# A change to a kernel

A Trainium2 kernel in Tile. Each change is traced through the code before it is run; then its result is given, and at the end why.

## The inputs

From the reference program:

~~~python
D_MODEL = 1024
BATCH = 1
SEQ = 512
DEPTH = 1
CONV_DIM = 512
CONV_WIDTH = 31
GLA_HEADS = 4
GLA_DK = 128
GLA_DV = 256
GLA_LOWRANK = 16
GLA_TAU = 16.0
GLA_CHUNK = 64
QK_DIM = GLA_HEADS * GLA_DK
V_DIM = GLA_HEADS * GLA_DV
N_BRANCH = 2
N_GROUPS = 4
EXPERTS_PER_GROUP = 8
N_EXPERTS = N_GROUPS * EXPERTS_PER_GROUP
TOP_K = 2
D_EXPERT = 512
EPS = 1e-6
N_MOD = 6
IN_SIZES = (2 * CONV_DIM, QK_DIM, QK_DIM, V_DIM, V_DIM, GLA_LOWRANK, N_BRANCH * D_MODEL)
IN_DIM = 2 * CONV_DIM + 2 * QK_DIM + 2 * V_DIM + GLA_LOWRANK + N_BRANCH * D_MODEL
kernel_name = "hybrid_conv_gla_hmoe_adaln_block"
_drawn_inputs = setup_inputs
def setup_inputs(seed: int = 0) -> dict:
    key = jax.random.key(seed)
    ks = jax.random.split(key, 32)
    f32 = jnp.float32
    L, D = DEPTH, D_MODEL
    def nrm(k, shape, scale):
        return jax.random.normal(k, shape, f32) * scale
    def gain(k, shape):
        return 1.0 + 0.05 * jax.random.normal(k, shape, f32)
    return {
        "x": jax.random.normal(ks[0], (BATCH, SEQ, D), f32),
        "c": jax.random.normal(ks[1], (BATCH, D), f32),
        "w_ada": nrm(ks[2], (L, D, N_MOD * D), 0.5 * D ** -0.5),
        "b_ada": nrm(ks[3], (L, N_MOD * D), 0.02),
        "g_norm1": gain(ks[4], (L, D)),
        "w_in": nrm(ks[5], (L, D, IN_DIM), D ** -0.5),
        "w_dw": nrm(ks[6], (L, CONV_WIDTH, 1, CONV_DIM), CONV_WIDTH ** -0.5),
        "b_dw": nrm(ks[7], (L, CONV_DIM), 0.02),
        "g_conv_ln": gain(ks[8], (L, CONV_DIM)),
        "b_conv_ln": nrm(ks[9], (L, CONV_DIM), 0.02),
        "w_conv_pw": nrm(ks[10], (L, CONV_DIM, D), CONV_DIM ** -0.5),
        "b_conv_pw": nrm(ks[11], (L, D), 0.02),
        "w_a2": nrm(ks[12], (L, GLA_LOWRANK, QK_DIM), GLA_LOWRANK ** -0.5),
        "b_a2": nrm(ks[13], (L, QK_DIM), 0.02),
        "g_gla_norm": gain(ks[14], (L, V_DIM)),
        "w_gla_o": nrm(ks[15], (L, V_DIM, D), V_DIM ** -0.5),
        "w_out": nrm(ks[16], (L, D, D), D ** -0.5),
        "g_norm2": gain(ks[17], (L, D)),
        "w_router_g": nrm(ks[18], (L, D, N_GROUPS), D ** -0.5),
        "b_router_g": nrm(ks[19], (L, N_GROUPS), 0.01),
        "w_router_e": nrm(ks[20], (L, D, N_EXPERTS), D ** -0.5),
        "b_router_e": nrm(ks[21], (L, N_EXPERTS), 0.01),
        "w1": nrm(ks[22], (L, N_EXPERTS, D, D_EXPERT), D ** -0.5),
        "w3": nrm(ks[23], (L, N_EXPERTS, D, D_EXPERT), D ** -0.5),
        "w2": nrm(ks[24], (L, N_EXPERTS, D_EXPERT, D), D_EXPERT ** -0.5),
        "w_ada_f": nrm(ks[25], (D, 2 * D), 0.5 * D ** -0.5),
        "b_ada_f": nrm(ks[26], (2 * D,), 0.02),
        "g_final": gain(ks[27], (D,)),
    }
def setup_inputs(seed=0):
    import zlib
    import numpy as np
    out = dict(_drawn_inputs(seed))
    spreads = {}
    factors = {'b_ada': 3.148,
     'g_norm1': 4.174,
     'b_dw': 8.0,
     'g_conv_ln': 6.823,
     'b_conv_ln': 23.778,
     'b_conv_pw': 23.677,
     'b_a2': 8.0,
     'g_gla_norm': 7.477,
     'g_norm2': 3.353,
     'b_router_g': 8.0,
     'b_router_e': 31.064}
    for name, (base, spread) in spreads.items():
        noise = np.random.default_rng([zlib.crc32(name.encode()), seed]).standard_normal(out[name].shape)
        drawn = base * np.exp(spread * noise) if base else spread * noise
        out[name] = __import__('jax').numpy.asarray(drawn.astype(out[name].dtype))
    for name, factor in factors.items():
        out[name] = (out[name] * factor).astype(out[name].dtype)
    return out
~~~

## The kernel

This version passes the check below. Parts that the changes do not touch are left out, as marked.

~~~python
from contextlib import ExitStack
import concourse.bass as bass
import concourse.tile as tile
from concourse import mybir
from concourse._compat import with_exitstack
from concourse.masks import make_identity
F32 = mybir.dt.float32
F32R = mybir.dt.float32r
BF16 = mybir.dt.bfloat16
I32 = mybir.dt.int32
U32 = mybir.dt.uint32
AF = mybir.ActivationFunctionType
ALU = mybir.AluOpType
PSUM = bass.MemoryType.PSUM
P = 128
S = 512
D = 1024
ND = D // P
NT = S // P
CONV = 512
NC = CONV // P
WID = 31
H = 4
DK = 128
DV = 256
RANK = 16
TAU = 16.0
NG = 4
EPG = 8
NE = NG * EPG
NR = NG + NE
NP = NE // 2
DE = 512
CAP = 64
EPS = 1e-6
QSCALE = DK ** -0.5
BIG = 3.0e38
OFF_Q = 2 * CONV
OFF_K = OFF_Q + H * DK
OFF_V = OFF_K + H * DK
OFF_R = OFF_V + H * DV
OFF_A1 = OFF_R + H * DV
OFF_G = OFF_A1 + RANK
CW = 256
LO_EVERY = 2
BEHIND = 150
@with_exitstack
def kernel_body(ctx: ExitStack, tc: tile.TileContext, a, dbg=None):
    nc = tc.nc
    V, A, G, T, SY = nc.vector, nc.scalar, nc.gpsimd, nc.tensor, nc.sync
    def tt(out, in0, in1, op):
        V.tensor_tensor(out, in0, in1, op=op)
    def stt(out, in0, scalar, in1, op0, op1):
        V.scalar_tensor_tensor(out, in0, scalar, in1, op0=op0, op1=op1)
    def split(src, hi, lo):
        A.copy(hi, src)
        tt(lo, src, hi.bitcast(F32), ALU.subtract)
    cp = ctx.enter_context(tc.tile_pool(name="cp", bufs=1))
    ps = ctx.enter_context(tc.tile_pool(name="ps", bufs=1, space=PSUM))
    ctx.enter_context(tc.manual_schedule(engines={mybir.EngineType.SP}))
    plo_stack, pa_stack = ExitStack(), ExitStack()
    plo = plo_stack.enter_context(tc.tile_pool(name="plo", bufs=1))
    pa = pa_stack.enter_context(tc.tile_pool(name="pa", bufs=1))
    LOW = {"raw": (4, D), "raw8": (2, 2 * D), "hi": (2, D), "lo": (3, D), "zy": (9, 512), "yc": (8, 512), "v": (4, D), "qk": (8, 512), "tmp": (4, 512), "acc": (2, D)}
    HIGH = {"sr": (4, D), "b": (4, 512), "dd": (2, 512), "mm": (2, 512), "attn": (2, 512),
            "eb": (1, 512), "kd": (1, 512), "kt": (1, 512)}
    def tl(tag, name, shape=None, dt=F32):
        n, w = LOW.get(tag) or HIGH[tag]
        return (plo if tag in LOW else pa).tile([P, w] if shape is None else list(shape), dt, tag=tag, bufs=n, name=name)
    def bank(tag, name):
        n = {"mm": 3, "bg": 1, "tr": 2, "g": 2}[tag]
        return ps.tile([P, 512], F32, tag=tag, bufs=n, name=name)
    rows0 = pa.tile([8, P], F32, tag="rows", bufs=3, name="rows0")
    rows1 = pa.tile([24, P], F32, tag="rows", bufs=3, name="rows1")
    w_ada = a["w_ada"][0].rearrange("(k p) f -> p k f", p=P)
    w_in = a["w_in"][0].rearrange("(k p) f -> p k f", p=P)
    xin, adaw, wst = {}, {}, {}
    def load_x(t):
        xin[t] = tl("v", f"x{t}")
        SY.dma_start(xin[t], a["x"][0, t * P:(t + 1) * P, :])
    def load_ada(j):
        if j % 2 == 0 or j == ND - 1:
            whole = tl("raw8", f"adaw{j}", (P, ND, 2, P))
            adaw[j, 0], adaw[j, 1] = whole[:, 0:4], whole[:, 4:8]
        else:
            adaw[j, 0], adaw[j, 1] = (tl("raw", f"adaw{j}_{h}", (P, 4, 2, P)) for h in range(2))
        for h in range(2):
            for g in range(2):
                SY.dma_start(adaw[j, h][:, :, g, :], w_ada[:, 4 * h:4 * h + 4, g * D + j * P:g * D + (j + 1) * P])
    def load_w(j):
        wst[j] = tl("zy", f"wst{j}", (P, 2, CW))
        SY.dma_start(wst[j], w_in[:, j, 0:2 * CONV].rearrange("p (g f) -> p g f", g=2)[:, :, 0:CW])
# ... lines 93 to 99 left out
    wa1 = pa.tile([P, ND, RANK], F32, name="wa1")
# ... lines 101 to 107 left out
    rows2 = pa.tile([WID * NC, P], F32, tag="rows", bufs=3, name="rows2")
    rows3 = pa.tile([28, P], F32, tag="rows", bufs=3, name="rows3")
    rows4 = pa.tile([24, P], F32, tag="rows", bufs=3, name="rows4")
    def load_rows():
        SY.dma_start(wa2[0:RANK, :], a["w_a2"][0])
        SY.dma_start(wa2[32:33, :], a["b_a2"])
        SY.dma_start(rows2, a["w_dw"][0].rearrange("w o (t p) -> (w o t) p", p=P))
        SY.dma_start(rows3[0:4, :], a["b_dw"][0].rearrange("(k p) -> k p", p=P))
        SY.dma_start(rows3[4:8, :], a["g_conv_ln"][0].rearrange("(k p) -> k p", p=P))
        SY.dma_start(rows3[8:12, :], a["b_conv_ln"][0].rearrange("(k p) -> k p", p=P))
        SY.dma_start(rows3[12:20, :], a["b_conv_pw"][0].rearrange("(k p) -> k p", p=P))
        SY.dma_start(rows3[20:28, :], a["g_gla_norm"][0].rearrange("(k p) -> k p", p=P))
        SY.dma_start(rows4[0:16, :], a["b_ada"][0, 3 * D:5 * D].rearrange("(k p) -> k p", p=P))
        SY.dma_start(rows4[16:24, :], a["g_norm2"][0].rearrange("(k p) -> k p", p=P))
    ident = cp.tile([P, P], F32, name="ident")
    make_identity(nc, ident)
    fold = cp.tile([P, NR], F32, name="fold")
    tt(fold, ident[:, 0:NR], ident[:, 64:64 + NR], ALU.add)
    epsc = cp.tile([P, 1], F32, name="epsc")
    V.memset(epsc, EPS)
    tri = pa.tile([P, P], F32, name="tri")
    G.memset(tri, 1.0 / TAU)
    G.affine_select(tri, tri, [[1, P]], ALU.is_ge, 0.0, base=0, channel_multiplier=-1)
    ones = cp.tile([P, P], F32, name="ones")
    V.memset(ones, 1.0)
    onesc = plo.tile([P, P], F32, name="onesc")
    V.memset(onesc, 1.0 / CONV)
    strict = cp.tile([P, P], BF16, name="strict")
    G.memset(strict, 1.0)
    G.affine_select(strict, strict, [[1, P]], ALU.is_gt, 0.0, base=0, channel_multiplier=-1)
    onesb = cp.tile([P, P], BF16, name="onesb")
# ... lines 139 to 141 left out
    G.iota(ii, [[1, P]], base=0, channel_multiplier=0)
    G.iota(jj, [[0, P]], base=0, channel_multiplier=1)
    iota128 = cp.tile([P, P], F32, name="iota128")
    V.tensor_scalar(iota128, ii, 1.0, None, op0=ALU.add)
# ... lines 146 to 149 left out
    G.affine_select(xf, xf, [[1, P]], ALU.is_gt, 0.0, base=0, channel_multiplier=-1)
    grp = cp.tile([P, NE], F32, name="grp")
    for q in range(NG):
        V.memset(grp[:, q * EPG:(q + 1) * EPG], float(q + NG))
    halves = cp.tile([P, NE], F32, name="halves")
    V.memset(halves[:, 0:NP], 1.0)
    V.memset(halves[:, NP:NE], float(CAP + 1))
    lvs = cp.tile([P, 8], F32, name="lvs")
# ... lines 158 to 160 left out
    for l in range(7):
        masks[l] = pa.tile([P, P], U32, name=f"mask{l}")
        V.tensor_scalar(masks[l], xf, float(1 << l), None, op0=ALU.is_ge)
    pt = bank("tr", "pt_c0")
    T.transpose(pt[:, 0:ND], rows0, ident[0:ND, 0:ND])
    cact = cp.tile([P, ND], F32, name="cact")
    A.activation(cact, pt[:, 0:ND], AF.Silu)
    cols1 = pa.tile([P, 24], F32, name="cols1")
    pt = bank("tr", "pt_c1")
    T.transpose(pt[:, 0:24], rows1, ident[0:24, 0:24])
    V.tensor_copy(cols1, pt[:, 0:24])
    g1b = pa.tile([P, ND], F32, name="g1b")
    stt(g1b, cols1[:, 8:16], 1.0, cols1[:, 16:24], ALU.add, ALU.mult)
    ssx = pa.tile([P, NT], F32, name="ssx")
    rx = pa.tile([P, NT], F32, name="rx")
    for t in range(NT):
        junk = tl("sr", f"junk{t}")
        A.activation(junk, xin[t], AF.Square, accum_out=ssx[:, t:t + 1])
    A.activation(rx, ssx, AF.Sqrt, bias=epsc, scale=1.0 / D)
# ... lines 180 to 185 left out
    uhi = cp.tile([P, ND, S], F32R, tag="U", bufs=2, name="uhi")
    ulo = cp.tile([P, ND, S], F32R, tag="U", bufs=2, name="ulo")
# ... lines 188 to 195 left out
    G.tensor_tensor(wa1l, wa1p, wa1h.bitcast(F32), op=ALU.subtract)
    def passes(mm, o, ahi, alo, bhi, blo, first, last):
        mm(o, ahi, bhi, start=first, stop=False)
        mm(o, ahi, blo, start=False, stop=False)
        mm(o, alo, bhi, start=False, stop=last)
    def modulation(j):
# ... lines 202 to 210 left out
        px = bank("tr", f"px{j}")
        for t in range(NT):
            T.transpose(px[:, t * P:(t + 1) * P], xin[t][:, j * P:(j + 1) * P], ident)
        pc = bank("g", f"pc{j}")
        for g in range(2):
            T.matmul(pc[:, g:g + 1], ac[:, g * P:(g + 1) * P], ones[:, 0:1], start=True, stop=True)
        ab = pa.tile([P, 2], F32, tag="ab", bufs=2, name=f"ab{j}")
# ... lines 218 to 221 left out
        A.activation(uf, px, AF.Identity, bias=ab[:, 0:1], scale=ab[:, 1:2])
# ... lines 223 to 233 left out
        G.tensor_tensor(wlo, wst[j], whi.bitcast(F32), op=ALU.subtract)
# ... lines 235 to 243 left out
    background, rate = [], [0]
    turn, lo_v = [0], [2]
    def low_part(lo, raw, hi):
        turn[0] += 1
        (V if turn[0] % LO_EVERY < lo_v[0] else G).tensor_tensor(lo, raw, hi.bitcast(F32), op=ALU.subtract)
    chain = [None]
    NOSYNC = mybir.DependencyInfo(mybir.DependencyClass.NoSync, mybir.DependencyReason.DATA)
    raw_ins = lambda ins: getattr(ins, "ins", ins)
    def after(ins, other):
        tc.add_manual_dep(raw_ins(ins), raw_ins(other).name, NOSYNC, reason="order")
    class stream:
        def __init__(self):
            self.first = True
        def mm(self, *args, **kw):
            ins = T.matmul(*args, **kw)
            if self.first and chain[0] is not None:
                after(ins, chain[0])
            self.first = False
            self.last = ins
        def end(self):
            chain[0] = self.last
    def piece(src, name):
        shape = list(src.shape)
        raw = tl("raw", "raw" + name, shape)
# ... lines 268 to 278 left out
    def feature_tile(w, f, uh, ul, evac, name):
        n = w.shape[1]
        so = stream()
        hi, lo = piece(w[:, :, f * P:(f + 1) * P], f"{name}{f}")
        o = bank("mm", f"fm{name}{f}")
        for k in range(n):
            passes(so.mm, o, hi[:, k, :], lo[:, k, :], uh(k), ul(k), k == 0, k == n - 1)
        so.end()
        evac(o)
    def feature_major(off, evac):
        for i in range(CW // P):
            feature_tile(w_in[:, :, off:off + CW], i, lambda k: uhi[:, k, :], lambda k: ulo[:, k, :],
                         lambda o, i=i: evac(i, o), f"w{off}_")
# ... lines 292 to 306 left out
    cols2 = pa.tile([P, WID * NC], F32, name="cols2")
    pt = bank("tr", "pt_c2")
    T.transpose(pt[:, 0:WID * NC], rows2, ident[0:WID * NC, 0:WID * NC])
    V.tensor_scalar(cols2, pt[:, 0:WID * NC], 0.5, None, op0=ALU.mult)
    cols3 = plo.tile([P, 28], F32, name="cols3")
    pt = bank("tr", "pt_c3")
    T.transpose(pt[:, 0:28], rows3, ident[0:28, 0:28])
    V.tensor_copy(cols3, pt[:, 0:28])
    cols4 = plo.tile([P, 24], F32, name="cols4")
    pt = bank("tr", "pt_c4")
    T.transpose(pt[:, 0:24], rows4, ident[0:24, 0:24])
    V.tensor_copy(cols4, pt[:, 0:24])
    gq = plo.tile([P, ND], F32, name="gq")
    V.tensor_scalar(gq, cols3[:, 20:28], 0.25, None, op0=ALU.mult)
    bpwh = plo.tile([P, ND], F32, name="bpwh")
# ... lines 322 to 324 left out
    def conv_taps(ct):
        wc = lambda w: cols2[:, w * NC + ct:w * NC + ct + 1]
        V.tensor_scalar(y[ct], z[ct], wc(WID - 1), cols3[:, ct:ct + 1], op0=ALU.mult, op1=ALU.add)
        for w in range(WID - 2, -1, -1):
            s = WID - 1 - w
            stt(y[ct][:, s:], z[ct][:, 0:S - s], wc(w), y[ct][:, s:], ALU.mult, ALU.add)
    def gate(ct, pz, pg):
        sg = tl("tmp", f"sg{ct}")
        A.activation(sg, pg, AF.Tanh, scale=0.5)
        stt(z[ct], sg, 1.0, pz, ALU.add, ALU.mult)
    gate(0, acc0[0], acc0[2])
    gate(1, acc0[1], acc0[3])
    held, gate_of = {}, [None]
# ... lines 338 to 369 left out
    def ev_q(base):
        def ev(i, o):
            for t in range(NT):
                A.activation(qb[t][:, base + i, :], o[:, t * P:(t + 1) * P], AF.Copy, scale=QSCALE)
        return ev
    def ev_k(base):
        def ev(i, o):
            for t in range(NT):
                A.copy(kb[t][:, base + i, :], o[:, t * P:(t + 1) * P])
        return ev
# ... lines 380 to 387 left out
        at = tl("attn", f"attn{t}", (P, H, P))
# ... lines 389 to 393 left out
        bf = b.rearrange("p h i -> p (h i)")
# ... lines 395 to 416 left out
        def ev_v(q, o, c=c):
            for g in range(2):
                A.copy(vt[2 * q + g][:, c * CW:(c + 1) * CW], o[:, g, :])
# ... lines 420 to 422 left out
    s1 = tl("yc", "csum")
# ... lines 424 to 426 left out
    T.matmul(pmean, onesc, s1, start=True, stop=True)
# ... lines 428 to 436 left out
    T.matmul(pvar, onesc, s2, start=True, stop=True)
    rstd = tl("yc", "rstd")
    A.activation(rstd, pvar, AF.Sqrt, bias=epsc)
# ... lines 440 to 443 left out
        A.activation(y[ct], y[ct], AF.Silu, bias=cols3[:, 8 + ct:9 + ct], scale=cols3[:, 4 + ct:5 + ct])
# ... lines 445 to 448 left out
        def ev_r(q, o, c=c):
            th = tl("tmp", f"th{c}_{q}", (P, 2, CW))
            gate_of[0] = A.activation(th, o, AF.Tanh, scale=0.5)
            for g in range(2):
                stt(sr[2 * q + g][:, c * CW:(c + 1) * CW], th[:, g, :], 1.0, o[:, g, :], ALU.add, ALU.mult)
        token_major(OFF_R + c * CW, ev_r)
    st = pa.tile([P, H, DV], F32, name="st")
    so = pa.tile([P, NT, H], F32, name="so")
    def block(t):
        b = held["b", t]
        at = attn[t]
# ... lines 460 to 469 left out
        if t + 1 < NT:
# ... lines 471 to 479 left out
            el = pa.tile([P, H], F32, tag="el", bufs=1, name=f"el{t}")
# ... lines 481 to 500 left out
    A.activation(so, so, AF.Sqrt, bias=epsc, scale=1.0 / DV)
# ... lines 502 to 507 left out
    for k in range(ND):
# ... lines 509 to 513 left out
        pt = bank("tr", f"pot{k}")
        for t in range(NT):
            T.transpose(pt[:, t * P:(t + 1) * P], sr[t][:, k * P:(k + 1) * P], ident)
        A.activation(oh[k][0], pt, AF.Copy, scale=gq[:, k:k + 1])
        stt(oh[k][1], pt, gq[:, k:k + 1], oh[k][0].bitcast(F32), ALU.mult, ALU.subtract)
    pa_stack.close()
    pr = ctx.enter_context(tc.tile_pool(name="pr", bufs=1, side="right", reuse_waits="tile"))
    ga2r, bfr, afr = (pr.tile([P, D], F32, name=n) for n in ("ga2r", "bfr", "afr"))
    SLOTS = {"rows": 1, "wo0": 2, "wo1": 2}
    def big(tag, name, shape, dt=F32):
        return pr.tile(list(shape), dt, tag=tag, bufs=SLOTS[tag], name=name)
    plate = []
    def late(tag, name, n=1, shape=(P, 512), dt=F32):
        return plate[0].tile(list(shape), dt, tag=tag, bufs=n, name=name)
    ga1r = big("rows", "ga1r", (P, D))
    w_o = a["w_out"][0].rearrange("(k p) f -> p k f", p=P)
    wo = {}
    def load_wo(c, k4):
        for i in range(2):
            k = 4 * k4 + 2 * i
            raw = late("woraw", f"woraw{c}{k}", 2, (P, 2, 512)) if c else tl("raw", f"woraw{c}{k}", (P, 2, 512))
            (SY if c else A).dma_start(raw, w_o[:, k:k + 2, c * 512:(c + 1) * 512])
            w = big(f"wo{i}", f"wo{c}{k4}{i}", (P, 2, 2, 512), F32R)
            A.copy(w[:, 0], raw)
            low_part(w[:, 1], raw, w[:, 0])
            for e in range(2):
                wo[c, k + e] = w[:, 0, e], w[:, 1, e]
    w_af = a["w_ada_f"].rearrange("(k p) f -> p k f", p=P)
    held_acc = {}
    last_gate = gate_of[0]
    def ada_sums(src, col, name):
        def step(k2):
            if k2 == 0:
                held_acc[name] = tl("acc", f"acc_{name}")
            acc = held_acc[name]
            w = tl("raw8", f"aw_{name}{k2}", (P, 2, D))
            after(A.dma_start(w, src[:, 2 * k2:2 * k2 + 2, col:col + D]), last_gate)
            for e in range(2):
                k = 2 * k2 + e
                if k == 0:
                    V.tensor_scalar(acc, w[:, e], cact[:, 0:1], None, op0=ALU.mult)
                else:
                    stt(acc, w[:, e], cact[:, k:k + 1], acc, ALU.mult, ALU.add)
        return [lambda k=k: step(k) for k in range(ND // 2)]
    def ada_col(out, col, bias, gain, name):
        def finish():
            acc = held_acc[name]
            o = bank("bg", f"pr_{name}")
            with tc.high_priority():
                for k in range(ND):
                    T.matmul(o[:, k:k + 1], acc[:, k * P:(k + 1) * P], ones[:, 0:1], start=True, stop=True)
                tt(out, o[:, 0:ND], bias, ALU.add)
                if gain is not None:
                    stt(out, out, 1.0, gain, ALU.add, ALU.mult)
        return ada_sums(w_ada, col, name) + [finish]
    def ada_row(out, src, col, bias, gain, name):
        def finish():
            acc = held_acc[name]
            bt = tl("tmp", f"bias_{name}", (P, D // 2))
            for i in range(2):
                A.dma_start(bt[32 * i:32 * i + 1, :], bias[:, i * 512:(i + 1) * 512])
                tt(acc[0:1, i * 512:(i + 1) * 512], acc[0:1, i * 512:(i + 1) * 512], bt[32 * i:32 * i + 1, :], ALU.add)
            if gain is not None:
                A.dma_start(out, gain.partition_broadcast(P).rearrange("p o e -> p (o e)"))
            for i in range(2):
                cs = slice(i * 512, (i + 1) * 512)
                o = bank("bg", f"pr_{name}{i}")
                with tc.high_priority():
                    T.matmul(o, ones, acc[:, cs], start=True, stop=True)
                if gain is None:
                    A.copy(out[:, cs], o)
                else:
                    stt(out[:, cs], o, 1.0, out[:, cs], ALU.add, ALU.mult)
        return ada_sums(src, col, name) + [finish]
    a2c = cp.tile([P, ND], F32, name="a2c")
    b2c = cp.tile([P, ND], F32, name="b2c")
    b_ada = lambda g: a["b_ada"][0:1, g * D:(g + 1) * D]
    b_af = a["b_ada_f"].rearrange("(o f) -> o f", o=1)
    background += ada_col(a2c, 4 * D, cols4[:, 8:16], cols4[:, 16:24], "a2")
    background += ada_col(b2c, 3 * D, cols4[:, 0:8], None, "b2")
    background += ada_row(ga1r, w_ada, 2 * D, b_ada(2), None, "ga1")
    background += ada_row(ga2r, w_ada, 5 * D, b_ada(5), None, "ga2")
    background += ada_row(bfr, w_af, 0, b_af[:, 0:D], None, "bf")
    background += ada_row(afr, w_af, D, b_af[:, D:2 * D], a["g_final"].rearrange("(o f) -> o f", o=1), "af")
    background += [lambda k4=k4: load_wo(0, k4) for k4 in range(2)]
    yc = []
    for c in range(4):
        def ev_g0(i, o, c=c):
            yc.append(tl("yc", f"yc{2 * c + i}"))
            A.activation(yc[-1], o, AF.Tanh, scale=0.5)
# ... lines 604 to 622 left out
        def ev_g1(i, o, c=c):
            th1.append(tl("zy", f"th1_{2 * c + i}"))
            A.activation(th1[-1], o, AF.Tanh, scale=0.5)
        feature_major(OFF_G + D + c * CW, ev_g1)
    w_go = a["w_gla_o"][0].rearrange("(k p) f -> p k f", p=P)
    mhi = cp.tile([P, ND, S], F32R, tag="U", bufs=2, name="mhi")
    mlo = cp.tile([P, ND, S], F32R, tag="U", bufs=2, name="mlo")
    def ev_m(f):
        def ev(o):
            stt(th1[f], th1[f], 1.0, o, ALU.add, ALU.mult)
            tt(yc[f], yc[f], th1[f], ALU.add)
            split(yc[f], mhi[:, f, :], mlo[:, f, :])
        return ev
# ... lines 636 to 641 left out
    pb = ctx.enter_context(tc.tile_pool(name="pb", bufs=1, reuse_waits="tile"))
    hx = pb.tile([P, NT, D], F32, name="hx")
    ohs = pb.tile([P, NT, NE], BF16, name="ohs")
    comb = pb.tile([P, NT, NE], F32, name="comb")
    posf = pb.tile([P, NT, NE], F32, name="posf")
    sp = pb.tile([P, NT, NP], F32, name="sp")
    wp = pb.tile([P, NT, NP], F32, name="wp")
    ss2 = pb.tile([P, NT, 2], F32, name="ss2")
    r2 = pb.tile([P, NT], F32, name="r2")
    gm = pb.tile([P, NT, 8], F32, name="gm")
    em = pb.tile([P, NT, 8], F32, name="em")
    first = pb.tile([P, NT, NE], F32, name="first")
    second = pb.tile([P, NT, NE], F32, name="second")
    lgs = pb.tile([P, NT, NG + NR], F32, name="lgs")
    sel0 = pb.tile([P, NT, 2 * P], F32R, name="sel0")
    NW = 10
    pslab = ctx.enter_context(tc.tile_pool(name="pslab", bufs=1, reuse_waits="tile"))
    plate_stack = ExitStack()
    plate.append(plate_stack.enter_context(tc.tile_pool(name="plate", bufs=1, reuse_waits="tile")))
    for k4 in range(2):
# ... lines 662 to 669 left out
    for t in range(NT):
        SY.dma_start(hx[:, t, :], a["x"][0, t * P:(t + 1) * P, :])
    wra = late("wra", "wra", 1, (P, ND, 64))
    wrb = late("wrb", "wrb", 1, (P, NR, ND))
    const = late("const", "const", 1, (P, NR))
    def router_constants():
        tt(wra, wr, a2c.unsqueeze(2).to_broadcast([P, ND, 64]), ALU.mult)
        tt(wrb.rearrange("p e k -> p k e"), wr[:, :, 0:NR], b2c.unsqueeze(2).to_broadcast([P, ND, NR]), ALU.mult)
        V.tensor_reduce(const, wrb, mybir.AxisListType.X, ALU.add)
        pl = bank("g", "plgb")
        T.matmul(pl[:, 0:NR], ones, const, start=True, stop=True)
        tt(const, pl[:, 0:NR], br, ALU.add)
    half_logits, banks = {}, {}
    def logits_half(row, c, name):
        pt = bank("tr", f"pu{name}{c}")
# ... lines 685 to 696 left out
    def logits(name):
        pl = banks[name][:, P:P + NR]
        for c in range(2):
            T.matmul(pl, half_logits[name, c], fold, start=(c == 0), stop=(c == 1))
        return pl
    def out_pass(o, t, c, k):
        us = slice(t * P, (t + 1) * P)
        passes(T.matmul, o, mhi[:, k, us], mlo[:, k, us], wo[c, k][0], wo[c, k][1], k == 0, k == ND - 1)
    def out_half(o, t, c):
        cs = slice(c * 512, (c + 1) * 512)
        tmp = late("tmp", f"wot{t}_{c}", 3)
        tt(tmp, o, ga1r[:, cs], ALU.mult)
        (G if c == 0 else V).tensor_tensor(hx[:, t, cs], hx[:, t, cs], tmp, op=ALU.add)
        junk = late("tmp", f"sq2_{t}_{c}", 3)
        A.activation(junk, hx[:, t, cs], AF.Square, accum_out=ss2[:, t, c:c + 1])
        logits_half(hx[:, t, cs], c, f"t{t}")
    def small(n, w, name, dt=F32):
        return late("r_" + n, f"r_{n}{name}", 2, (P, w), dt)
# ... lines 715 to 725 left out
        V.max(out=gm[:, t, :], in_=lg[:, 0:2 * NG])
        gi = sm("gi", 8, U32)
        V.max_index(out=gi, in_max=gm[:, t, :], in_values=lg[:, 0:2 * NG])
# ... lines 729 to 731 left out
        V.tensor_scalar(mk, grp, gf, None, op0=ALU.is_equal)
        V.copy_predicated(lm, mk, lg[:, 2 * NG:2 * NG + NE])
        V.max(out=em[:, t, :], in_=lm)
        ei = sm("ei", 8, U32)
        V.max_index(out=ei, in_max=em[:, t, :], in_values=lm)
# ... lines 737 to 755 left out
    def split_row(t):
        us = slice(t * P, (t + 1) * P)
        for c in range(2):
            row = hx[:, t, c * 512:(c + 1) * 512].rearrange("p (k i) -> p k i", k=4)
            hi = mhi[:, 4 * c:4 * c + 4, us]
            A.activation(hi, row, AF.Copy, scale=r2[:, t:t + 1])
            stt(mlo[:, 4 * c:4 * c + 4, us], row, r2[:, t:t + 1], hi.bitcast(F32), ALU.mult, ALU.subtract)
    def token_weights(t, last):
        sm = lambda n, w: pb.tile([P, w], F32, tag="w_" + n, bufs=2, name=f"w_{n}{t}")
        ng = sm("ng", 1)
        V.tensor_scalar(ng, gm[:, t, 0:1], -1.0, None, op0=ALU.mult)
        eg = sm("eg", NG)
        sg = sm("sg", 1)
        exp = A.activation(eg, lgs[:, t, NG:2 * NG], AF.Exp, bias=ng, accum_out=sg)
        after(exp, last)
        dv = sm("dv", 1)
        tt(dv, em[:, t, 1:2], em[:, t, 0:1], ALU.subtract)
        ed = sm("ed", 1)
        after(A.activation(ed, dv, AF.Exp), last)
        den = sm("den", 1)
        stt(den, ed, 1.0, sg, ALU.add, ALU.mult)
        w0 = sm("w0", 1)
        V.reciprocal(w0, den)
        w1 = sm("w1", 1)
        tt(w1, w0, ed, ALU.mult)
        V.tensor_scalar(comb[:, t, :], first[:, t, :], w0, None, op0=ALU.mult)
        stt(comb[:, t, :], second[:, t, :], w1, comb[:, t, :], ALU.mult, ALU.add)
        tt(wp[:, t, :], comb[:, t, 0:NP], comb[:, t, NP:NE], ALU.add)
# ... lines 784 to 801 left out
    mx = pb.tile([P, 1], F32, name="mx")
    V.tensor_reduce(mx, pcn[:, 0:NE], mybir.AxisListType.X, ALU.max)
    lv = pb.tile([P, 8], F32, name="lv")
    V.tensor_scalar(lv, lvs, mx, None, op0=ALU.is_lt)
    nl = pb.tile([P, 1], F32, name="nl")
    V.tensor_reduce(nl, lv, mybir.AxisListType.X, ALU.add)
    nli = pb.tile([P, 1], I32, name="nli")
    V.tensor_copy(nli, nl)
    plate_stack.close()
    px = ctx.enter_context(tc.tile_pool(name="px", bufs=1, reuse_waits="tile"))
    base = pb.tile([P, 1], F32, name="base")
    V.memset(base, 0.0)
    def slots(name):
        d = px.tile([P, NT, NE], F32, tag="s_d", name="s_d" + name)
        V.tensor_scalar(d, posf, base, None, op0=ALU.subtract)
        ok = px.tile([P, NT, NE], F32, tag="s_ok", name="s_ok" + name)
        V.tensor_scalar(ok, d, 0.0, None, op0=ALU.is_ge)
        tt(ok, ok, ohs, ALU.mult)
        lt = px.tile([P, NT, NE], F32, tag="s_lt", name="s_lt" + name)
        V.tensor_scalar(lt, d, float(CAP), None, op0=ALU.is_lt)
        tt(ok, ok, lt, ALU.mult)
        tt(d, d, halves.unsqueeze(1).to_broadcast([P, NT, NE]), ALU.add)
        tt(d, d, ok, ALU.mult)
        tt(sp, d[:, :, 0:NP], d[:, :, NP:NE], ALU.max)
    WORK = {"out": (2, 1024), "back": (3, 512), "wsl": (4, 1), "s1": (2, 512), "ht": (2, 512), "o": (2, 512)}
    def wk(tag, name, shape, dt=F32):
        return px.tile(list(shape), dt, tag=tag, bufs=WORK[tag][0], name=name)
    order = ["slab"] * NW + ["wo0"] * 2 + ["wo1"] * 2
    ring = ["slab"] * NW + ["wo0"] * 2
    count = [0]
    def half_slab(shape, name):
        i = count[0]
        count[0] += 1
        tag = order[i] if i < len(order) else ring[(i - len(order)) % len(ring)]
        if tag == "slab":
            return pslab.tile(list(shape), F32, tag="slab", bufs=NW, name=name)
        return big(tag, name, shape)
    def loads(wts, name):
        todo = []
        for m in ("w1", "w3"):
            todo += [((m, e, i), wts(m, e)[:, 4 * i:4 * i + 4, :]) for e in range(2) for i in range(2)]
        todo += [(("w2", e, i), wts("w2", e)[:, :, i * 512:(i + 1) * 512]) for i in range(2) for e in range(2)]
        got = {}
        def step(key, src):
            got[key] = half_slab(src.shape, f"{name}{key[0]}{key[1]}{key[2]}")
            SY.dma_start(got[key], src)
        return got, [lambda key=key, src=src: step(key, src) for key, src in todo]
    def experts(n, cols, wts, name, early=False, one_by_one=False):
        NSL = n * P
        sel2 = sel0
        for t in range(0 if early else NT):
            for q in range(n):
# ... lines 854 to 856 left out
        def gather(o, kk, t):
            for k2 in range(2):
                k = 2 * kk + k2
                us = slice(t * P, (t + 1) * P)
                for u in (mhi, mlo):
                    T.matmul(o[:, k2 * 256:k2 * 256 + NSL], u[:, k, us], sel2[:, t, 0:NSL],
                             start=(t == 0 and k2 == 0 and u is mhi), stop=(t == NT - 1 and k2 == 1 and u is mlo))
# ... lines 864 to 882 left out
        if early:
            for t in range(NT):
                token_weights(t, last)
        back, ws, res = [], [], []
        for q in range(n):
            pw = bank("g", f"pw{name}{q}")
            for t in range(NT):
                T.matmul(pw[:, 0:1], sel2[:, t, q * P:(q + 1) * P].bitcast(F32), cols(q)[1][:, t], start=(t == 0), stop=(t == NT - 1))
            w = wk("wsl", f"wsl{name}{q}", [P, 1])
            V.tensor_copy(w, pw[:, 0:1])
            ws.append(w)
            pt = bank("tr", f"pbk{name}{q}")
            for t in range(NT):
                T.transpose(pt[:, t * P:(t + 1) * P], sel2[:, t, q * P:(q + 1) * P].bitcast(F32), ident)
# ... lines 897 to 899 left out
        for q in range(n):
            w = wts(q)
            for m, wn in (("a", "w1"), ("b", "w3")):
# ... lines 903 to 907 left out
                if m == "a":
                    s1 = wk("s1", f"s1{name}{q}", [P, DE])
                    A.activation(s1, o, AF.Silu)
                else:
                    tt(s1, s1, o, ALU.mult)
            pt = bank("tr", f"pht{name}{q}")
            for f in range(4):
                T.transpose(pt[:, f * P:(f + 1) * P], s1[:, f * P:(f + 1) * P], ident)
            ht = wk("ht", f"ht{name}{q}", [P, 4, P])
            A.copy(ht.rearrange("p f s -> p (f s)"), pt)
            ohl = big("wo1", f"ohl{name}{q}", [P, 2, D], F32R)
            for c in range(2):
                o = bank("mm", f"po{name}{q}{c}")
                cs = slice(c * 512, (c + 1) * 512)
                for f in range(4):
                    for e in range(2):
                        T.matmul(o[64 * e:64 * e + 64, :], ht[:, f, 64 * e:64 * e + 64], w["w2", e, c][:, f, :],
                                 start=(f == 0), stop=(f == 3), tile_position=(0, 64 * e))
                ob = wk("o", f"o{name}{q}{c}", [P, 512])
                stt(ob, o, ws[q], ga2r[:, cs], ALU.mult, ALU.mult)
                split(ob, ohl[:, 0, cs], ohl[:, 1, cs])
            res.append(ohl)
            if one_by_one or q == n - 1:
                qs = [q] if one_by_one else list(range(n))
                for c in range(2):
                    for t in range(NT):
                        o = bank("mm", f"pc{name}{t}{c}{q}")
                        cs = slice(c * 512, (c + 1) * 512)
                        for z in qs:
                            for i in range(2):
                                T.matmul(o, back[z][:, t * P:(t + 1) * P], res[z][:, i, cs],
                                         start=(z == qs[0] and i == 0), stop=(z == qs[-1] and i == 1))
                        tt(hx[:, t, cs], hx[:, t, cs], o, ALU.add)
    pair_weights = lambda p: (lambda m, e: a[m][0, p + NP * e].rearrange("(k p) f -> p k f", p=P))
    gots, todo = zip(*[loads(pair_weights(p), f"p{p}_") for p in range(NP)])
    todo = [step for steps in todo for step in steps]
    def weights(p):
        while todo and count[0] < 12 * (p + 1) + 2:
            todo.pop(0)()
        return gots[p]
    for g in range(NP // 2):
        experts(2, lambda q: (sp[:, :, 2 * g + q:2 * g + q + 1], wp[:, :, 2 * g + q:2 * g + q + 1]),
                lambda q: weights(2 * g + q), f"g{g}_", g == 0, g == NP // 2 - 1)
    more = nc.values_load(nli[0:1, 0:1], min_val=0, max_val=7)
    with tc.For_i(0, more):
        V.tensor_scalar(base, base, float(CAP), None, op0=ALU.add)
        slots("m")
        with tc.For_i(0, NP) as p:
            spc = px.tile([P, NT, 1], F32, tag="spc", name="spc")
            V.tensor_copy(spc, sp[:, :, bass.ds(p, 1)])
            wpc = px.tile([P, NT, 1], F32, tag="wpc", name="wpc")
            V.tensor_copy(wpc, wp[:, :, bass.ds(p, 1)])
            got, steps = loads(lambda m, e: a[m][0, bass.ds(p + NP * e, 1)].rearrange("e (k p) f -> p (e k) f", p=P), "m_")
            for step in steps:
                step()
            experts(1, lambda q: (spc, wpc), lambda q: got, "m_")
    ss3 = pb.tile([P, NT, 2], F32, name="ss3")
    r3 = pb.tile([P, NT], F32, name="r3")
    for t in range(NT):
        o = wk("out", f"out{t}", (P, D))
        for c in range(2):
            cs = slice(c * 512, (c + 1) * 512)
            A.activation(o[:, cs], hx[:, t, cs], AF.Square, accum_out=ss3[:, t, c:c + 1])
        tt(r3[:, t:t + 1], ss3[:, t, 0:1], ss3[:, t, 1:2], ALU.add)
        A.activation(r3[:, t:t + 1], r3[:, t:t + 1], AF.Sqrt, bias=epsc, scale=1.0 / D)
        V.reciprocal(r3[:, t:t + 1], r3[:, t:t + 1])
        for c in range(2):
            cs = slice(c * 512, (c + 1) * 512)
            stt(o[:, cs], hx[:, t, cs], r3[:, t:t + 1], afr[:, cs], ALU.mult, ALU.mult)
            (V if c == 0 else G).tensor_tensor(o[:, cs], o[:, cs], bfr[:, cs], op=ALU.add)
        SY.dma_start(a["out"][0, t * P:(t + 1) * P, :], o)
_INS = ["x", "c", "w_ada", "b_ada", "g_norm1", "w_in", "w_dw", "b_dw", "g_conv_ln", "b_conv_ln",
# ... lines 980 to 982 left out
def kernel(**inputs):
# ... lines 984 to 988 left out
    for name in _INS:
        v = np.ascontiguousarray(inputs[name])
        arrays[f"in_{name}"] = v
        aps[name] = nc.dram_tensor(f"in_{name}", v.shape, mybir.dt.from_np(v.dtype), kind="ExternalInput").ap()
    aps["out"] = nc.dram_tensor("out_0", (1, S, D), F32, kind="ExternalOutput").ap()
    with tile.TileContext(nc) as tc:
# ... lines 995 to 998 left out
~~~

## The check

Each version is built for the chip and then run in the instruction-level simulator with its race detector on. The run must end, and the outputs must be finite and agree with the reference within bounds. A version can fail by a data race, a semaphore race, a deadlock, NaN or inf, wrong values, a read of memory that it has not written, or a refusal by the build. The simulator fills memory that was never written with NaN and refuses most reads of bytes that still belong to an earlier tile. Tile gives a tile its slot at its first write; tiles of one tag take their slots in the order in which the code first writes them, while other ready work may be reordered; a deadlock over slots is found when the kernel is built.

## Change 1, to the kernel above

~~~diff
--- before.py
+++ after.py
@@ -107,6 +107,7 @@
     V.memset(wa2, 0.0)
     rows2 = pa.tile([WID * NC, P], F32, tag="rows", bufs=3, name="rows2")
     rows3 = pa.tile([28, P], F32, tag="rows", bufs=3, name="rows3")
+    rows5 = pa.tile([24, P], F32, tag="rows", bufs=3, name="rows5")
     rows4 = pa.tile([24, P], F32, tag="rows", bufs=3, name="rows4")
     def load_rows():
         SY.dma_start(wa2[0:RANK, :], a["w_a2"][0])
@@ -118,6 +119,8 @@
         SY.dma_start(rows3[12:20, :], a["b_conv_pw"][0].rearrange("(k p) -> k p", p=P))
         SY.dma_start(rows3[20:28, :], a["g_gla_norm"][0].rearrange("(k p) -> k p", p=P))
         SY.dma_start(rows4[0:16, :], a["b_ada"][0, 3 * D:5 * D].rearrange("(k p) -> k p", p=P))
+        SY.dma_start(rows5[0:16, :], a["b_ada_f"].rearrange("(k p) -> k p", p=P))
+        SY.dma_start(rows5[16:24, :], a["g_final"].rearrange("(k p) -> k p", p=P))
         SY.dma_start(rows4[16:24, :], a["g_norm2"][0].rearrange("(k p) -> k p", p=P))
     ident = cp.tile([P, P], F32, name="ident")
     make_identity(nc, ident)
@@ -316,6 +319,10 @@
     pt = bank("tr", "pt_c4")
     T.transpose(pt[:, 0:24], rows4, ident[0:24, 0:24])
     V.tensor_copy(cols4, pt[:, 0:24])
+    cols5 = plo.tile([P, 24], F32, name="cols5")
+    pt = bank("tr", "pt_c5")
+    T.transpose(pt[:, 0:24], rows5, ident[0:24, 0:24])
+    V.tensor_copy(cols5, pt[:, 0:24])
     gq = plo.tile([P, ND], F32, name="gq")
     V.tensor_scalar(gq, cols3[:, 20:28], 0.25, None, op0=ALU.mult)
     bpwh = plo.tile([P, ND], F32, name="bpwh")
@@ -518,7 +525,7 @@
         stt(oh[k][1], pt, gq[:, k:k + 1], oh[k][0].bitcast(F32), ALU.mult, ALU.subtract)
     pa_stack.close()
     pr = ctx.enter_context(tc.tile_pool(name="pr", bufs=1, side="right", reuse_waits="tile"))
-    ga2r, bfr, afr = (pr.tile([P, D], F32, name=n) for n in ("ga2r", "bfr", "afr"))
+    ga2r = pr.tile([P, D], F32, name="ga2r")
     SLOTS = {"rows": 1, "wo0": 2, "wo1": 2}
     def big(tag, name, shape, dt=F32):
         return pr.tile(list(shape), dt, tag=tag, bufs=SLOTS[tag], name=name)
@@ -530,14 +537,16 @@
     wo = {}
     def load_wo(c, k4):
         for i in range(2):
-            k = 4 * k4 + 2 * i
-            raw = late("woraw", f"woraw{c}{k}", 2, (P, 2, 512)) if c else tl("raw", f"woraw{c}{k}", (P, 2, 512))
-            (SY if c else A).dma_start(raw, w_o[:, k:k + 2, c * 512:(c + 1) * 512])
             w = big(f"wo{i}", f"wo{c}{k4}{i}", (P, 2, 2, 512), F32R)
-            A.copy(w[:, 0], raw)
-            low_part(w[:, 1], raw, w[:, 0])
-            for e in range(2):
-                wo[c, k + e] = w[:, 0, e], w[:, 1, e]
+            n = 1 if c else 2
+            for e in range(0, 2, n):
+                k = 4 * k4 + 2 * i + e
+                raw = late("woraw", f"woraw{c}{k}", 2, (P, n, 512)) if c else tl("raw", f"woraw{c}{k}", (P, n, 512))
+                (SY if c else A).dma_start(raw, w_o[:, k:k + n, c * 512:(c + 1) * 512])
+                A.copy(w[:, 0, e:e + n], raw)
+                low_part(w[:, 1, e:e + n], raw, w[:, 0, e:e + n])
+                for m in range(n):
+                    wo[c, k + m] = w[:, 0, e + m], w[:, 1, e + m]
     w_af = a["w_ada_f"].rearrange("(k p) f -> p k f", p=P)
     held_acc = {}
     last_gate = gate_of[0]
@@ -555,7 +564,7 @@
                 else:
                     stt(acc, w[:, e], cact[:, k:k + 1], acc, ALU.mult, ALU.add)
         return [lambda k=k: step(k) for k in range(ND // 2)]
-    def ada_col(out, col, bias, gain, name):
+    def ada_col(out, col, bias, gain, name, src=w_ada):
         def finish():
             acc = held_acc[name]
             o = bank("bg", f"pr_{name}")
@@ -565,7 +574,7 @@
                 tt(out, o[:, 0:ND], bias, ALU.add)
                 if gain is not None:
                     stt(out, out, 1.0, gain, ALU.add, ALU.mult)
-        return ada_sums(w_ada, col, name) + [finish]
+        return ada_sums(src, col, name) + [finish]
     def ada_row(out, src, col, bias, gain, name):
         def finish():
             acc = held_acc[name]
@@ -585,16 +594,14 @@
                 else:
                     stt(out[:, cs], o, 1.0, out[:, cs], ALU.add, ALU.mult)
         return ada_sums(src, col, name) + [finish]
-    a2c = cp.tile([P, ND], F32, name="a2c")
-    b2c = cp.tile([P, ND], F32, name="b2c")
+    a2c, b2c, afc, bfc = (cp.tile([P, ND], F32, name=n) for n in ("a2c", "b2c", "afc", "bfc"))
     b_ada = lambda g: a["b_ada"][0:1, g * D:(g + 1) * D]
-    b_af = a["b_ada_f"].rearrange("(o f) -> o f", o=1)
     background += ada_col(a2c, 4 * D, cols4[:, 8:16], cols4[:, 16:24], "a2")
     background += ada_col(b2c, 3 * D, cols4[:, 0:8], None, "b2")
     background += ada_row(ga1r, w_ada, 2 * D, b_ada(2), None, "ga1")
     background += ada_row(ga2r, w_ada, 5 * D, b_ada(5), None, "ga2")
-    background += ada_row(bfr, w_af, 0, b_af[:, 0:D], None, "bf")
-    background += ada_row(afr, w_af, D, b_af[:, D:2 * D], a["g_final"].rearrange("(o f) -> o f", o=1), "af")
+    background += ada_col(bfc, 0, cols5[:, 0:8], None, "bf", w_af)
+    background += ada_col(afc, D, cols5[:, 8:16], cols5[:, 16:24], "af", w_af)
     background += [lambda k4=k4: load_wo(0, k4) for k4 in range(2)]
     yc = []
     for c in range(4):
@@ -654,7 +661,7 @@
     second = pb.tile([P, NT, NE], F32, name="second")
     lgs = pb.tile([P, NT, NG + NR], F32, name="lgs")
     sel0 = pb.tile([P, NT, 2 * P], F32R, name="sel0")
-    NW = 10
+    NW = 12
     pslab = ctx.enter_context(tc.tile_pool(name="pslab", bufs=1, reuse_waits="tile"))
     plate_stack = ExitStack()
     plate.append(plate_stack.enter_context(tc.tile_pool(name="plate", bufs=1, reuse_waits="tile")))
@@ -670,7 +677,7 @@
     for t in range(NT):
         SY.dma_start(hx[:, t, :], a["x"][0, t * P:(t + 1) * P, :])
     wra = late("wra", "wra", 1, (P, ND, 64))
-    wrb = late("wrb", "wrb", 1, (P, NR, ND))
+    wrb = late("tmp", "wrb", 3, (P, NR, ND))
     const = late("const", "const", 1, (P, NR))
     def router_constants():
         tt(wra, wr, a2c.unsqueeze(2).to_broadcast([P, ND, 64]), ALU.mult)
@@ -823,7 +830,7 @@
         tt(d, d, halves.unsqueeze(1).to_broadcast([P, NT, NE]), ALU.add)
         tt(d, d, ok, ALU.mult)
         tt(sp, d[:, :, 0:NP], d[:, :, NP:NE], ALU.max)
-    WORK = {"out": (2, 1024), "back": (3, 512), "wsl": (4, 1), "s1": (2, 512), "ht": (2, 512), "o": (2, 512)}
+    WORK = {"back": (3, 512), "wsl": (4, 1), "s1": (2, 512), "ht": (2, 512), "o": (2, 512)}
     def wk(tag, name, shape, dt=F32):
         return px.tile(list(shape), dt, tag=tag, bufs=WORK[tag][0], name=name)
     order = ["slab"] * NW + ["wo0"] * 2 + ["wo1"] * 2
@@ -836,17 +843,56 @@
         if tag == "slab":
             return pslab.tile(list(shape), F32, tag="slab", bufs=NW, name=name)
         return big(tag, name, shape)
-    def loads(wts, name):
+    def loads(wts, name, tail=False):
         todo = []
         for m in ("w1", "w3"):
             todo += [((m, e, i), wts(m, e)[:, 4 * i:4 * i + 4, :]) for e in range(2) for i in range(2)]
-        todo += [(("w2", e, i), wts("w2", e)[:, :, i * 512:(i + 1) * 512]) for i in range(2) for e in range(2)]
+        todo += [(("w2", e, i), wts("w2", e)[:, :, i * 512:(i + 1) * 512]) for i in range(1 if tail else 2) for e in range(2)]
         got = {}
         def step(key, src):
             got[key] = half_slab(src.shape, f"{name}{key[0]}{key[1]}{key[2]}")
             SY.dma_start(got[key], src)
-        return got, [lambda key=key, src=src: step(key, src) for key, src in todo]
-    def experts(n, cols, wts, name, early=False, one_by_one=False):
+        def part(i):
+            w = half_slab((P, 2, 4, 256), f"{name}w2part{i}")
+            for e in range(2):
+                got["w2", e, i] = w[:, e]
+                SY.dma_start(w[:, e], wts("w2", e)[:, :, (i + 1) * 256:(i + 2) * 256])
+        steps = [lambda key=key, src=src: step(key, src) for key, src in todo]
+        if tail:
+            steps += [lambda i=i: part(i) for i in (1, 2)]
+        return got, steps
+    def final(name):
+        rows = half_slab((P, 2, D), f"rows{name}")
+        for j, col in enumerate((afc, bfc)):
+            for c in range(2):
+                dg = wk("o", f"dg{name}{j}{c}", [P, 512])
+                tt(dg.rearrange("p (k i) -> p k i", k=4), ident.unsqueeze(1).to_broadcast([P, 4, P]),
+                   col[:, 4 * c:4 * c + 4].unsqueeze(2).to_broadcast([P, 4, P]), ALU.mult)
+                o = bank("tr", f"prow{name}{j}{c}")
+                T.matmul(o, ones, dg, start=True, stop=True)
+                A.copy(rows[:, j, c * 512:(c + 1) * 512], o)
+        ha = [half_slab((P, 2, D), f"ha{name}{i}") for i in range(2)]
+        out = [half_slab((P, 2, D), f"out{name}{i}") for i in range(2)]
+        ss = px.tile([P, NT, 4], F32, tag="f_ss", name="ss" + name)
+        V.memset(ss, 0.0)
+        r = px.tile([P, NT], F32, tag="f_r", name="r" + name)
+        A.activation(r[:, 0:1], epsc, AF.Sqrt)
+        def norm(t, i, c0, c1, last):
+            cs = slice(c0, c1)
+            h, o, rt = ha[t // 2][:, t % 2], out[t // 2][:, t % 2], r[:, t:t + 1]
+            A.activation(o[:, cs], hx[:, t, cs], AF.Square, accum_out=ss[:, t, i:i + 1])
+            (V if last else G).tensor_tensor(h[:, cs], hx[:, t, cs], rows[:, 0, cs], op=ALU.mult)
+            if last:
+                V.tensor_reduce(rt, ss[:, t, :], mybir.AxisListType.X, ALU.add)
+                A.activation(rt, rt, AF.Sqrt, bias=epsc, scale=1.0 / D)
+                V.reciprocal(rt, rt)
+                m = 768
+                stt(o[:, 0:m], h[:, 0:m], rt, rows[:, 1, 0:m], ALU.mult, ALU.add)
+                A.activation(o[:, m:D], h[:, m:D], AF.Copy, scale=rt)
+                G.tensor_tensor(o[:, m:D], o[:, m:D], rows[:, 1, m:D], op=ALU.add)
+                SY.dma_start(a["out"][0, t * P:(t + 1) * P, :], o)
+        return norm
+    def experts(n, cols, wts, name, early=False, tail=False):
         NSL = n * P
         sel2 = sel0
         for t in range(0 if early else NT):
@@ -883,14 +929,8 @@
         if early:
             for t in range(NT):
                 token_weights(t, last)
-        back, ws, res = [], [], []
+        back, res = [], []
         for q in range(n):
-            pw = bank("g", f"pw{name}{q}")
-            for t in range(NT):
-                T.matmul(pw[:, 0:1], sel2[:, t, q * P:(q + 1) * P].bitcast(F32), cols(q)[1][:, t], start=(t == 0), stop=(t == NT - 1))
-            w = wk("wsl", f"wsl{name}{q}", [P, 1])
-            V.tensor_copy(w, pw[:, 0:1])
-            ws.append(w)
             pt = bank("tr", f"pbk{name}{q}")
             for t in range(NT):
                 T.transpose(pt[:, t * P:(t + 1) * P], sel2[:, t, q * P:(q + 1) * P].bitcast(F32), ident)
@@ -910,39 +950,48 @@
                     A.activation(s1, o, AF.Silu)
                 else:
                     tt(s1, s1, o, ALU.mult)
+            pw = bank("g", f"pw{name}{q}")
+            for t in range(NT):
+                T.matmul(pw[:, 0:1], sel2[:, t, q * P:(q + 1) * P].bitcast(F32), cols(q)[1][:, t], start=(t == 0), stop=(t == NT - 1))
+            ws = wk("wsl", f"wsl{name}{q}", [P, 1])
+            V.tensor_copy(ws, pw[:, 0:1])
             pt = bank("tr", f"pht{name}{q}")
             for f in range(4):
                 T.transpose(pt[:, f * P:(f + 1) * P], s1[:, f * P:(f + 1) * P], ident)
             ht = wk("ht", f"ht{name}{q}", [P, 4, P])
             A.copy(ht.rearrange("p f s -> p (f s)"), pt)
             ohl = big("wo1", f"ohl{name}{q}", [P, 2, D], F32R)
-            for c in range(2):
+            res.append(ohl)
+            last = q == n - 1
+            norm = final(f"f{name}") if tail and last else None
+            pieces = [(0, 512), (512, 768), (768, 1024)] if norm else [(0, 512), (512, 1024)]
+            for c, (c0, c1) in enumerate(pieces):
+                cs, nw = slice(c0, c1), c1 - c0
                 o = bank("mm", f"po{name}{q}{c}")
-                cs = slice(c * 512, (c + 1) * 512)
                 for f in range(4):
                     for e in range(2):
-                        T.matmul(o[64 * e:64 * e + 64, :], ht[:, f, 64 * e:64 * e + 64], w["w2", e, c][:, f, :],
+                        T.matmul(o[64 * e:64 * e + 64, 0:nw], ht[:, f, 64 * e:64 * e + 64], w["w2", e, c][:, f, :],
                                  start=(f == 0), stop=(f == 3), tile_position=(0, 64 * e))
-                ob = wk("o", f"o{name}{q}{c}", [P, 512])
-                stt(ob, o, ws[q], ga2r[:, cs], ALU.mult, ALU.mult)
+                ob = wk("o", f"o{name}{q}{c}", [P, nw])
+                stt(ob, o[:, 0:nw], ws, ga2r[:, cs], ALU.mult, ALU.mult)
                 split(ob, ohl[:, 0, cs], ohl[:, 1, cs])
-            res.append(ohl)
-            if one_by_one or q == n - 1:
-                qs = [q] if one_by_one else list(range(n))
-                for c in range(2):
-                    for t in range(NT):
-                        o = bank("mm", f"pc{name}{t}{c}{q}")
-                        cs = slice(c * 512, (c + 1) * 512)
-                        for z in qs:
-                            for i in range(2):
-                                T.matmul(o, back[z][:, t * P:(t + 1) * P], res[z][:, i, cs],
-                                         start=(z == qs[0] and i == 0), stop=(z == qs[-1] and i == 1))
-                        tt(hx[:, t, cs], hx[:, t, cs], o, ALU.add)
+                if not (tail or last):
+                    continue
+                qs = [q] if tail else range(n)
+                for t in range(NT):
+                    o = bank("mm", f"pc{name}{t}{c}{q}")
+                    for z in qs:
+                        for i in range(2):
+                            T.matmul(o[:, 0:nw], back[z][:, t * P:(t + 1) * P], res[z][:, i, cs],
+                                     start=(z == qs[0] and i == 0), stop=(z == qs[-1] and i == 1))
+                    tt(hx[:, t, cs], hx[:, t, cs], o[:, 0:nw], ALU.add)
+                    if norm:
+                        norm(t, c, c0, c1, c == len(pieces) - 1)
     pair_weights = lambda p: (lambda m, e: a[m][0, p + NP * e].rearrange("(k p) f -> p k f", p=P))
-    gots, todo = zip(*[loads(pair_weights(p), f"p{p}_") for p in range(NP)])
+    gots, todo = zip(*[loads(pair_weights(p), f"p{p}_", p == NP - 1) for p in range(NP)])
     todo = [step for steps in todo for step in steps]
     def weights(p):
-        while todo and count[0] < 12 * (p + 1) + 2:
+        while todo and count[0] < 12 * p + len(order):
             todo.pop(0)()
         return gots[p]
     for g in range(NP // 2):
@@ -961,21 +1010,9 @@
             for step in steps:
                 step()
             experts(1, lambda q: (spc, wpc), lambda q: got, "m_")
-    ss3 = pb.tile([P, NT, 2], F32, name="ss3")
-    r3 = pb.tile([P, NT], F32, name="r3")
-    for t in range(NT):
-        o = wk("out", f"out{t}", (P, D))
-        for c in range(2):
-            cs = slice(c * 512, (c + 1) * 512)
-            A.activation(o[:, cs], hx[:, t, cs], AF.Square, accum_out=ss3[:, t, c:c + 1])
-        tt(r3[:, t:t + 1], ss3[:, t, 0:1], ss3[:, t, 1:2], ALU.add)
-        A.activation(r3[:, t:t + 1], r3[:, t:t + 1], AF.Sqrt, bias=epsc, scale=1.0 / D)
-        V.reciprocal(r3[:, t:t + 1], r3[:, t:t + 1])
-        for c in range(2):
-            cs = slice(c * 512, (c + 1) * 512)
-            stt(o[:, cs], hx[:, t, cs], r3[:, t:t + 1], afr[:, cs], ALU.mult, ALU.mult)
-            (V if c == 0 else G).tensor_tensor(o[:, cs], o[:, cs], bfr[:, cs], op=ALU.add)
-        SY.dma_start(a["out"][0, t * P:(t + 1) * P, :], o)
+        norm = final("r_")
+        for t in range(NT):
+            norm(t, 0, 0, D, True)
 _INS = ["x", "c", "w_ada", "b_ada", "g_norm1", "w_in", "w_dw", "b_dw", "g_conv_ln", "b_conv_ln",
         "w_conv_pw", "b_conv_pw", "w_a2", "b_a2", "g_gla_norm", "w_gla_o", "w_out", "g_norm2",
         "w_router_g", "b_router_g", "w_router_e", "b_router_e", "w1", "w3", "w2",
@@ -991,7 +1028,7 @@
         arrays[f"in_{name}"] = v
         aps[name] = nc.dram_tensor(f"in_{name}", v.shape, mybir.dt.from_np(v.dtype), kind="ExternalInput").ap()
     aps["out"] = nc.dram_tensor("out_0", (1, S, D), F32, kind="ExternalOutput").ap()
-    with tile.TileContext(nc) as tc:
+    with tile.TileContext(nc, schedule_with_timeline_sim=True) as tc:
         kernel_body(tc, aps)
     r = run_bass_kernel_spmd(nc, [arrays], core_ids=[0])
     return r.results[0]["out_0"]
~~~

### Trace

1. The diff, in order.
 - `rows5` [24,128] joins tag `rows` (3 slots), with two SP DMAs between the halves of `rows4`.
 - `cols5` in `plo`, through a `tr` bank.
 - `bfr`/`afr` leave `pr`.
 - `load_wo` stages one k at a time for c=1.
 - `ada_col` gains `src`; `afc`, `bfc` in `cp` replace the rows.
 - `NW` 10 to 12; `wrb` moves to tag `tmp`; tag `out` goes.
 - `loads` gains `tail`, with `part`; `final` and `norm` are new.
 - `experts`: `pw` moves, combine goes inside the piece loop, `tail` replaces `one_by_one`.
 - `weights` bound; final norm goes inside the outer `For_i`; `schedule_with_timeline_sim=True`.

2. Tag `rows`. First writes run rows0, rows1, rows2, rows3, rows4, rows5, since `rows4[0:16]` is written before `rows5[0:16]`. rows3 takes the slot freed by `pt_c0`, rows4 the one freed by `pt_c1`, rows5 the one freed by the `pt_c2` transpose of rows2. Does SP, kept in code order by `manual_schedule`, stall in a cycle? rows2 is complete before rows5, so its transpose needs nothing behind rows5 by itself. But `pt_c2` is a `tr` tile after `px7`, and `px7` lies in `modulation(7)`, whose matmul chain needs ada weights. If any `load_ada` or `load_w` follows `load_rows()` on SP, a cycle is possible. The call of `load_rows` is among left-out lines, so this stays open and is not counted as found.

3. `cols5` values. `b_ada_f` has 2048 values, 16 rows; `g_final` 8 rows; 24 in all. Columns 0:8 are shift, 8:16 scale bias, 16:24 gain. `ada_col(bfc, 0, cols5[:, 0:8], None, ...)` gives shift; `ada_col(afc, D, ...)` gives `(1 + o + bias) * gain`. The old rows used the same column halves. The list length per item stays 4 sums plus a finish. `cols5` sits beside `cols4` in `plo` and is read in the same background work.

4. `load_wo`. For c=0, n=2 and e=0 only: same shape as before. For c=1, e=0 and 1, each raw is [P,1,512]; `w[:, 0, e:e+1]` matches, and `wo[c, k+m] = w[:, 0, e+m]`, with k including e, gives k=0..7 once each. The third raw waits for the first copy, which waits for wo0's earlier tile: the same condition as the third raw had before.

5. `wrb`: 36×8×4 = 1152 bytes in a 2048-byte `tmp` slot. It is released by the `tensor_reduce` into `const`, which depends on no other `tmp` tile.

6. Space. Slabs add 2×8192 = 16384 bytes. `bfr`/`afr` give back 8192. In the `px` phase tag `out` gives back 2×4096 = 8192; `afc`, `bfc`, `ss`, `r` add 64+64+16 = 144; `ss3`, `r3` return 48. Net is about +96 bytes. In the `plate` phase woraw returns 4096 and wrb 1152, net about +3.2 KB, but `plate` was smaller than `px` in its printed tiles: wra 2048, woraw 4096, tmp 6144, const 144, about 12.4 KB against back 6144, s1, ht, o 4096 each, 18.4 KB. The complete total has left-out tiles, so it cannot be formed; growth at the printed peak is about 100 bytes.

7. Slab counts. `order` has 16 entries, `ring` 14. `weights(0)` loads counts 0..15; 14 and 15 (pair 1's w1, e=1) take the wo1 slots. `ohl` for q=0 then waits for pair 1's w1 matmuls. Can these run first? Their loads are already issued; q=0's `g` banks are freed by the Silu, the `tt` and the `tensor_copy`, so a `g` bank is available and `s1` has two slots. The new `bound 12 * p + len(order)` equals the old form, 12p+14, with the new length. `weights(1)` loads 16..27; 27 reuses the slab of count 11, the last of pair 0. No cycle. In the middle, count 12p+15 needs count 12p+1, read by the group about to run.

8. Tail pair. Eight w1/w3 halves, two w2 halves (i=0) and two parts give 12, counts 180..191. `part(1)` loads columns 512:768, `part(2)` 768:1024, under keys c=1 and 2, matching pieces of 256. [P,2,4,256] is 8192 bytes. `tail` holds for p=15, and `norm` exists only at group 7, q=1, which is pair 15. q=0 there uses two pieces with pair 14's ordinary w2 halves.

9. `final` slabs: counts 192..196, ring positions 8..12, so four slabs and one wo0. They need counts 178, 179 (pair 14's w2, already read) and 180, 181, 182 (pair 15's w1, read by `s1`). First-write order puts out0 ahead of ha0 and ha1, all needing only such releases.

10. `final` values. `dg[p,k,i] = ident[p,i]*col[p,k]`; a ones matmul sums to `col[i,k]`, replicated on all partitions, for feature 128k+i. N is 512, one bank. The output is copied by ScalarE to SBUF, so GpSimd reads `rows` and `hx` only from SBUF; the Trainium skill's PSUM page bars it from PSUM, and no such operand appears.

11. `norm`. Is `ss` column 3 unwritten when four columns are reduced? `V.memset(ss, 0.0)` closes it, also for the loop form with only column 0 filled. `h` over 0:512, 512:768, 768:1024 is all written before the last piece reads 0:768 and 768:1024. Squares land in `o` and are overwritten afterwards, with both ranges covered. `hx` is never changed by `norm`, so the overflow loop can keep adding to it.

12. Combine. `res.append(ohl)` comes before the writes, but matmuls follow `split` for that piece. For n=2 ordinary groups q=0 continues; q=1 combines z=0,1 per piece, start at z=0,i=0 and stop at z=1,i=1. For n=1 the range is 0 for both. For the tail each q adds alone. `norm(t, c, ...)` follows the last add of that range.

13. `pw` now follows the a/b matmuls; `sel2` is still this group's, since the next selection is written in the next call, and `wp` is written in `token_weights` earlier. Rebinding `last` to a bool comes after the printed `token_weights(t, last)`; lines 897 to 907 are left out in part.

14. Loop. With `more` = 0 the tail has stored `out`. With more, `norm(t, 0, 0, D, True)` runs after the inner loop in each trip and stores the full rows again, behind the earlier store under Tile's dependency tracking. The last trip leaves the full sum.

15. Weighing. No printed line gives a fault. The riskiest new access is the five reused buffers in `final`; the ring line `ring[(i - len(order)) % len(ring)]` places them behind tiles already read. The remaining risk is the `rows5` wait on SP, which would be a deadlock found at the build if `load_rows()` precedes an ada load, plus the scheduling switch. The forecast is a pass.

Verdict before the run: it passes the check (chance of passing: 71 in 100).

### Result

The version passed the check.

## Why change 1 passed

A near version deadlocked:

~~~text
DeadlockException: Deadlock detected!
Tile p1_w110_4932 (needed by I-4933, InstDMACopy from kernel.py::849) is waiting for a slot of tag 'wo1' of pool 'pr' (bufs=2); all of that tag's slots are held by ohlg0_0_4905, p1_w101_4852.
If the tiles on a line above must be live at the same time, raise bufs= for their tag or give some of them another tag.
  line 995, in kernel: with tile.TileContext(nc) as tc:
~~~

From that version to this one (the hunks that bear on the fault; 10 others are left out):

~~~diff
--- before.py
+++ after.py
@@ -657,5 +662,5 @@
     lgs = pb.tile([P, NT, NG + NR], F32, name="lgs")
     sel0 = pb.tile([P, NT, 2 * P], F32R, name="sel0")
-    NW = 11
+    NW = 12
     pslab = ctx.enter_context(tc.tile_pool(name="pslab", bufs=1, reuse_waits="tile"))
     plate_stack = ExitStack()
@@ -918,31 +962,35 @@
             A.copy(ht.rearrange("p f s -> p (f s)"), pt)
             ohl = big("wo1", f"ohl{name}{q}", [P, 2, D], F32R)
-            for c in range(2):
+            res.append(ohl)
+            last = q == n - 1
+            norm = final(f"f{name}") if tail and last else None
+            pieces = [(0, 512), (512, 768), (768, 1024)] if norm else [(0, 512), (512, 1024)]
+            for c, (c0, c1) in enumerate(pieces):
+                cs, nw = slice(c0, c1), c1 - c0
                 o = bank("mm", f"po{name}{q}{c}")
-                cs = slice(c * 512, (c + 1) * 512)
                 for f in range(4):
                     for e in range(2):
-                        T.matmul(o[64 * e:64 * e + 64, :], ht[:, f, 64 * e:64 * e + 64], w["w2", e, c][:, f, :],
+                        T.matmul(o[64 * e:64 * e + 64, 0:nw], ht[:, f, 64 * e:64 * e + 64], w["w2", e, c][:, f, :],
                                  start=(f == 0), stop=(f == 3), tile_position=(0, 64 * e))
-                ob = wk("o", f"o{name}{q}{c}", [P, 512])
-                stt(ob, o, ws, ga2r[:, cs], ALU.mult, ALU.mult)
+                ob = wk("o", f"o{name}{q}{c}", [P, nw])
+                stt(ob, o[:, 0:nw], ws, ga2r[:, cs], ALU.mult, ALU.mult)
                 split(ob, ohl[:, 0, cs], ohl[:, 1, cs])
-            res.append(ohl)
-            if one_by_one or q == n - 1:
-                qs = [q] if one_by_one else list(range(n))
-                for c in range(2):
-                    for t in range(NT):
-                        o = bank("mm", f"pc{name}{t}{c}{q}")
-                        cs = slice(c * 512, (c + 1) * 512)
-                        for z in qs:
-                            for i in range(2):
-                                T.matmul(o, back[z][:, t * P:(t + 1) * P], res[z][:, i, cs],
-                                         start=(z == qs[0] and i == 0), stop=(z == qs[-1] and i == 1))
-                        tt(hx[:, t, cs], hx[:, t, cs], o, ALU.add)
+                if not (tail or last):
+                    continue
+                qs = [q] if tail else range(n)
+                for t in range(NT):
+                    o = bank("mm", f"pc{name}{t}{c}{q}")
+                    for z in qs:
+                        for i in range(2):
+                            T.matmul(o[:, 0:nw], back[z][:, t * P:(t + 1) * P], res[z][:, i, cs],
+                                     start=(z == qs[0] and i == 0), stop=(z == qs[-1] and i == 1))
+                    tt(hx[:, t, cs], hx[:, t, cs], o[:, 0:nw], ALU.add)
+                    if norm:
+                        norm(t, c, c0, c1, c == len(pieces) - 1)
     pair_weights = lambda p: (lambda m, e: a[m][0, p + NP * e].rearrange("(k p) f -> p k f", p=P))
-    gots, todo = zip(*[loads(pair_weights(p), f"p{p}_") for p in range(NP)])
+    gots, todo = zip(*[loads(pair_weights(p), f"p{p}_", p == NP - 1) for p in range(NP)])
     todo = [step for steps in todo for step in steps]
     def weights(p):
-        while todo and count[0] < 12 * (p + 1) + 2:
+        while todo and count[0] < 12 * p + len(order):
             todo.pop(0)()
         return gots[p]
~~~

The tightest place is tag `wo1` (`bufs=2`), which `order` gives to two weight tiles and which every `ohl` also uses. `ohlg0_0` is released only by group 0's combine at q=1, and that combine needs pair 1's weights. With both `wo1` weight tiles requested before `ohlg0_0`, no load of pair 1's `w1` waits for it.

In the near version `NW = 11`, so `order` has 15 entries, with counts 13 and 14 on `wo1`. Its bound `12 * (p + 1) + 2` is 14 at p=0, so `weights(0)` stops after count 13, which is `p1_w101`. `ohlg0_0` takes the other slot. `weights(1)` then asks for count 14, `p1_w110`, while `wo1` is held by `ohlg0_0` and `p1_w101`, exactly as the message prints. The matmuls that read `p1_w101` are among left-out lines 903 to 907, so that it is not freed first rests on the message.

Here `NW = 12`, `order` has 16 entries and `count[0] < 12 * p + len(order)` is 16 at p=0. Counts 14 and 15 are thus issued inside `weights(0)`. `ohlg0_0` waits instead for pair 1's `w1` matmuls, whose loads need nothing from it.

The passing kernel before the change had `NW = 10`: 14 entries and a bound of 14, equal by the constant. By the code, `NW = 12` with the old bound would request count 15 while `wo1` is held by `ohlg0_0` and `p1_w110`; whether `p1_w110` is freed first depends on the order of matmuls in left-out lines, so a deadlock there is not shown (not run). The rule comes from the code and the message.

On a chip. No chip run of this version is shown, and a pass in the simulator leaves that open.

The trace in hindsight. The forecast was right. Step 7 decided it: 16 entries, `weights(0)` covering counts 0..15, and `ohl` waiting on pair 1's `w1` reads recount correctly. It did not show what a smaller bound would do, and step 15 ranked the buffers of `final` as riskier than this.

Step 6 is false in "about +3.2 KB": 16384 − 8192 − 4096 − 1152 + 64 = 3008 bytes, or about 2,950 after taking off `ss3` and `r3`. Its +96 for the `px` phase recounts.

Step 2 left the `rows5` wait open because the call of `load_rows` is not printed; the pass settles that doubt and that of `schedule_with_timeline_sim=True` for the check. Step 6's total rested on left-out tiles; the build settles that it fits.

To carry over. When a change lengthens a prefetch list whose last entries share a tag with result tiles, check that the first call's load bound reaches the end of that list before the first result tile takes a slot.
